# A change to a kernel

A Trainium2 kernel in Tile. Each change is traced through the code before it is run; then its result is given, and at the end why.

## The inputs

From the reference program:

~~~python
D_MODEL = 2048
BATCH = 1
SEQ = 256
DEPTH = 2
GRID_W = 64
CTX_LEN = 256
D_MIX = D_MODEL
SGU_WIDTH = D_MIX // 2
SGU_GROUPS = 8
SGU_GROUP_DIM = SGU_WIDTH // SGU_GROUPS
CHUNK = 128
ATTN_WIDTH = D_MIX - SGU_WIDTH
HEAD_DIM = 128
N_Q_HEADS = ATTN_WIDTH // HEAD_DIM
N_KV_HEADS = 2
KV_WIDTH = N_KV_HEADS * HEAD_DIM
Q_BLOCK = 128
ROPE_THETA = 10000.0
EPS = 1e-6
SPLIT_POINTS = (
    SGU_WIDTH,
    2 * SGU_WIDTH,
    3 * SGU_WIDTH,
    3 * SGU_WIDTH + ATTN_WIDTH,
    3 * SGU_WIDTH + ATTN_WIDTH + KV_WIDTH,
    3 * SGU_WIDTH + ATTN_WIDTH + 2 * KV_WIDTH,
)
KV_START = SPLIT_POINTS[3]
KV_END = SPLIT_POINTS[5]
D_IN = SPLIT_POINTS[5] + ATTN_WIDTH
kernel_name = "hybrid_sgu_gqa_prefix_dit_block"
_drawn_inputs = setup_inputs
def setup_inputs(seed: int = 0) -> dict:
    key = jax.random.key(seed)
    ks = jax.random.split(key, 16)
    f32 = jnp.float32
    nrm = lambda k, shape: jax.random.normal(k, shape, f32)
    return {
        "x": nrm(ks[0], (BATCH, SEQ, D_MODEL)),
        "c": nrm(ks[1], (BATCH, D_MODEL)),
        "ctx": nrm(ks[2], (BATCH, CTX_LEN, D_MODEL)),
        "c_ctx": nrm(ks[3], (D_MODEL,)),
        "norm_w": 1.0 + 0.02 * nrm(ks[4], (DEPTH, D_MODEL)),
        "w_mod": 0.5 * D_MODEL ** -0.5 * nrm(ks[5], (DEPTH, D_MODEL, 3 * D_MODEL)),
        "b_mod": 0.01 * nrm(ks[6], (DEPTH, 3 * D_MODEL)),
        "w_in": D_MODEL ** -0.5 * nrm(ks[7], (DEPTH, D_MODEL, D_IN)),
        "w_sgu": CHUNK ** -0.5 * nrm(ks[8], (DEPTH, SGU_GROUPS, CHUNK, CHUNK)),
        "b_sgu": 1.0 + 0.02 * nrm(ks[9], (DEPTH, SGU_GROUPS, CHUNK)),
        "v_norm_w": 1.0 + 0.02 * nrm(ks[10], (DEPTH, SGU_GROUPS, SGU_GROUP_DIM)),
        "q_norm_w": 1.0 + 0.02 * nrm(ks[11], (DEPTH, HEAD_DIM)),
        "k_norm_w": 1.0 + 0.02 * nrm(ks[12], (DEPTH, HEAD_DIM)),
        "w_out": D_MIX ** -0.5 * nrm(ks[13], (DEPTH, D_MIX, D_MODEL)),
    }
def setup_inputs(seed=0):
    import zlib
    import numpy as np
    out = dict(_drawn_inputs(seed))
    spreads = {}
    factors = {'ctx': 5.516,
     'norm_w': 8.0,
     'b_mod': 6.729,
     'b_sgu': 8.0,
     'v_norm_w': 8.0,
     'q_norm_w': 8.0,
     'k_norm_w': 8.0}
    for name, (base, spread) in spreads.items():
        noise = np.random.default_rng([zlib.crc32(name.encode()), seed]).standard_normal(out[name].shape)
        drawn = base * np.exp(spread * noise) if base else spread * noise
        out[name] = __import__('jax').numpy.asarray(drawn.astype(out[name].dtype))
    for name, factor in factors.items():
        out[name] = (out[name] * factor).astype(out[name].dtype)
    return out
~~~

## The kernel

This version passes the check below. Parts that the changes do not touch are left out, as marked.

~~~python
from contextlib import ExitStack
import concourse.bass as bass
import concourse.tile as tile
from concourse import mybir
from concourse._compat import with_exitstack
F32 = mybir.dt.float32
F32R = mybir.dt.float32r
AF = mybir.ActivationFunctionType
ALU = mybir.AluOpType
AX = mybir.AxisListType
PSUM = bass.MemoryType.PSUM
P = 128
D = 2048
KT = D // P
SEQ = 256
CTX = 256
NTOK = SEQ + CTX
D_IN = 5632
EPS = 1e-6
HD = 128
# ... lines 21 to 30 stand in the diff
def mixer_kernel(ctx: ExitStack, tc: tile.TileContext, a, out):
    nc = tc.nc
    V, S, G, T = nc.vector, nc.scalar, nc.gpsimd, nc.tensor
    cp = ctx.enter_context(tc.tile_pool(name="const", bufs=1))
    u8 = ctx.enter_context(tc.tile_pool(name="u8", bufs=13))
    rawp = ctx.enter_context(tc.tile_pool(name="rawp", bufs=1))
    hlp = ctx.enter_context(tc.tile_pool(name="hlp", bufs=3))
    sp = ctx.enter_context(tc.tile_pool(name="small", bufs=2))
    accp = ctx.enter_context(tc.tile_pool(name="accp", bufs=4, space=PSUM))
    modp = ctx.enter_context(tc.tile_pool(name="modp", bufs=1, space=PSUM))
    msp = ctx.enter_context(tc.tile_pool(name="msp", bufs=3, space=PSUM))
    ctx.enter_context(tc.manual_schedule(engines={getattr(mybir.EngineType, e) for e in ("PE", "SP", "DVE", "Activation")}))
    cnt = [0]
    def nm(s):
        cnt[0] += 1
        return f"{s}_{cnt[0]}"
    def big(shape, dt=F32, s="big"):
        return u8.tile(shape, dt, tag="u8", name=nm(s))
    def ptile(shape, dt, s="pt"):
        return u8.tile(shape, dt, tag="pt", name=nm(s), bufs=2)
    def misc(s="ms"):
        return msp.tile([P, 512], F32, tag="ms", name=nm(s))
    def const(shape, s, dt=F32):
        return cp.tile(shape, dt, tag=s, name=nm(s))
    def small(shape, tag, dt=F32, bufs=None):
# ... lines 56 to 71 stand in the diff
    G.dma_start(out=sel, in_=a["sel"])
    ones = const([P, P], "ones")
    V.memset(ones, 1.0)
    nhalf = const([P, 16], "nhalf")
    V.memset(nhalf, -0.5)
# ... lines 77 to 82 stand in the diff
        L = {"l": l}
        bm = const([P, 3 * KT], f"bm{l}")
        nc.sync.dma_start(out=bm, in_=a["bmt"][l])
# ... lines 86 to 107 stand in the diff
            V.tensor_tensor(out=C, in0=cs[:, 0], in1=wb, op=ALU.mult)
            ws4 = view(w, "p (x h d) -> p x h d", x=2, h=2)
            for h in range(2):
                for n in range(NLAT):
                    V.tensor_tensor(
# ... lines 113 to 162 stand in the diff
        ks = slice(kt0, kt0 + n)
        V.tensor_tensor(out=L["B"][:, ks], in0=shift, in1=bc_s(L["bm"], kt0, n, 2), op=ALU.add)
        V.tensor_tensor(out=L["A"][:, ks], in0=scale, in1=bc_s(L["b1"], kt0, n, 2), op=ALU.add)
        V.tensor_tensor(out=L["A"][:, ks], in0=L["A"][:, ks], in1=bc_s(L["nw"], kt0, n, 2), op=ALU.mult)
    def mod_task(row0, ng, ns, pace, finish):
# ... lines 168 to 204 stand in the diff
                t[1] -= 1
                continue
            try:
                t[1] = (next(t[0]) or 1) - 1
            except StopIteration:
                tasks.remove(t)
    def three(ps, lh, rh, first, last):
        (lhi, llo), (rhi, rlo) = lh, rh
        T.matmul(ps, lhi, rhi, start=first, stop=False)
        T.matmul(ps, lhi, rlo, start=False, stop=False)
        T.matmul(ps, llo, rhi, start=False, stop=last)
    class Job:
        def __init__(self, W, col0, kind, n, operand, evac, order=(0, 1, 2, 3), pre=None, post=None):
            self.W, self.col0, self.kind, self.n = W, col0, kind, n
            self.operand, self.evac, self.order = operand, evac, order
            self.pre, self.post = pre, post
            self.ps = {}
        def units(self, i, pc):
            kt0 = 4 * self.order[i // 2] + 2 * (i % 2)
# ... lines 224 to 227 left out
                        self.ps[tt] = accp.tile([P, 512], F32, tag="acc", name=nm("acc"))
# ... lines 229 to 235 left out
            for fb in range(4):
                if first:
                    self.ps[fb] = accp.tile([P, 512], F32, tag="acc", name=nm("acc"))
                ps = self.ps[fb][:, :self.n]
                fs = slice(fb * P, (fb + 1) * P)
                for k in range(2):
                    three(ps, (pc[0][:, k, fs], pc[1][:, k, fs]), self.operand(kt0 + k),
                          first and k == 0, last and k == 1)
                if last:
# ... lines 245 to 270 stand in the diff
                    j.post()
    def rstd_of(ss, n, mean_n):
        r = small([P, 16], "rs", bufs=12)[:, :n]
        V.tensor_scalar(out=r, in0=ss, scalar1=1.0 / mean_n, scalar2=EPS, op0=ALU.mult, op1=ALU.add)
        G.tensor_tensor(out=r, in0=r, in1=nhalf[:, :n], op=ALU.pow)
        return r
    def bc_last(ap, n, w):
        return view(ap, "p (h o) -> p h o", o=1).broadcast_to([P, n, w])
# ... lines 279 to 294 stand in the diff
        qv = view(q, "p h (x e d) -> p h x e d", x=2, e=2)
        Sv = view(L["S" + key][:, tt], "p (o x e d) -> p o x e d", o=1, x=2, e=2)
# ... lines 297 to 302 stand in the diff
        S.copy(hi, ps)
# ... lines 304 to 353 stand in the diff
            vc = slice(hf * HD, (hf + 1) * HD)
            for c in range(nkt):
                kt_ = k0 // P + c
# ... lines 357 to 411 stand in the diff
        G.dma_start(out=ws, in_=a["wst"][l][:, 4 * hf:4 * hf + 4, :])
        bs = const([P, 4, P], "bs")
        load_bc(view(bs, "p g t -> p (g t)"), view(a["b_sgu"][l, 4 * hf:4 * hf + 4], "g t -> (g t)"))
# ... lines 415 to 426 stand in the diff
                op0=ALU.mult, op1=ALU.add)
            yield 1
    def rows_diag(p1, nt):
        r = rstd_of(p1[:, :nt], nt, D)
        dg = t2([P, 512], "dg")
        for t in range(nt):
            V.tensor_scalar(out=dg[:, t * P:(t + 1) * P], in0=ident, scalar1=r[:, t:t + 1], scalar2=None,
                            op0=ALU.mult)
        return dg
    def rows_bc(dg, nt):
        pb = misc("rsb")
        for t in range(nt):
            ts = slice(t * P, (t + 1) * P)
            T.matmul(pb[:, ts], ones, dg[:, ts], start=True, stop=True)
        return pb[:, :nt * P]
    def rstd_rows(sums, n):
        nt = n // P
        p1 = misc("rs1")
        for t in range(nt):
            T.matmul(p1[:, t:t + 1], sums[:, t * P:(t + 1) * P], ones[:, 0:1], start=True, stop=True)
        return rows_bc(rows_diag(p1, nt), nt)
# ... lines 448 to 528 stand in the diff
        ts = slice(tt * P, (tt + 1) * P)
# ... lines 530 to 537 stand in the diff
        def post():
            spawn(sgu_task(L0, S2[hf], hf, NT))
        return Job(w0, VS0 + 512 * hf, "tok", range(NT), lhs0,
                   lambda tt, ps: sgu_v(L0, S2[hf], hf, NT)(tt, ps), pre=pre, post=post)
    def new_mix(g, mk=big):
        MIX[g] = [mk([P, 4, NTOK], F32R, s=n_) for n_ in ("mh", "ml")]
    def gate_job0(col0, func, buf, g=None, mk=big, pre=None, post=None):
# ... lines 545 to 550 left out
    def mix_task(g, buf, wait):
        yield wait
        new_mix(g)
        for fb in range(4):
            to_mix(buf, MIX[g], fb)
            yield 1
    def mix0(kt, ts=slice(0, NTOK)):
        hi, lo = MIX[kt // 4]
        return hi[:, kt % 4, ts], lo[:, kt % 4, ts]
# ... lines 560 to 566 stand in the diff
                G.dma_start(out=x1[s][i], in_=view(a["xT"][8 * i * P:(8 * i + 8) * P, ts], "(k p) t -> p k t", p=P))
    def resid(L, kt, s, ps):
        xs = x1[s][kt // 8][:, kt % 8, :]
# ... lines 570 to 582 stand in the diff
        gate_job0(U0, GELU, lambda: S2[0]),
        gate_job0(ZA0, SILU, lambda: S2[0]),
        gate_job0(ZB0, SILU, lambda: qa0[0], 2, ptile),
        gate_job0(ZB0 + 512, SILU, lambda: qa0[1], 3),
        sgu_job0(1),
        gate_job0(U0 + 512, GELU, lambda: S2[1]),
# ... lines 589 to 592 left out
    h1 = [None, None]
    qkv1 = {}
    def rhs1(kt):
        return h1[0][kt // 8][:, kt % 8, :], h1[0][2 + kt // 8][:, kt % 8, :]
    def lhs1(kt, tt):
        hh = h1[tt // NLAT]
        ts = slice((tt % NLAT) * P, (tt % NLAT + 1) * P)
        return hh[kt // 8][:, kt % 8, ts], hh[2 + kt // 8][:, kt % 8, ts]
    def q_job1(hf):
        def pre():
            if hf == 0:
                qkv1["q"] = big([P, 2, NLAT, 4, P], s="qa")
        def ev(tt, ps):
            S.copy(view(qkv1["q"][:, hf, tt], "p h d -> p (h d)"), ps)
        return Job(w1, Q0 + 512 * hf, "tok", LAT, lhs1, ev, pre=pre)
    done1, S3, MX = [], [], {}
    def kv_pre1():
# ... lines 610 to 616 stand in the diff
                S3.append(big([P, 2, NLAT, 4, P], s="s2"))
        def post():
            spawn(sgu_task(L1, S3[0][:, hf], hf, NLAT))
        return Job(w1, VS0 + 512 * hf, "tok", LAT, lhs1,
                   lambda tt, ps: sgu_v(L1, S3[0][:, hf], hf, NLAT)(tt, ps), pre=pre, post=post)
    def gate_job1(col0, func, buf, g=None):
        def ev(fb, ps):
            if g is not None and fb == 0:
                assert g < 2 or done1
                t_ = big([P, 2, 4, SEQ], F32R, s="mx")
                MX[g] = (t_[:, 0], t_[:, 1])
            gate_evac(func, buf(), SEQ, None if g is None else MX[g])(fb, ps)
        return Job(w1, col0, "feat", SEQ, rhs1, ev)
    def mix1(kt):
        return MX[kt // 4][0][:, kt % 4, :], MX[kt // 4][1][:, kt % 4, :]
# ... lines 632 to 638 stand in the diff
    for hf in range(2):
        jobs += [sgu_job1(hf), gate_job1(U0 + 512 * hf, GELU, lambda hf=hf: S3[0][:, hf]),
                 gate_job1(ZA0 + 512 * hf, SILU, lambda hf=hf: S3[0][:, hf], hf)]
# ... lines 642 to 647 stand in the diff
    def last_unit(n, s, ts):
        _, i = st.seq[n]
        kt0 = 4 * (2, 3, 0, 1)[i // 2] + 2 * (i % 2)
        pc = st.pcs[n]
        for fb in range(4):
            o_ = pl[s][fb // 2][:, (fb % 2) * SEQ:(fb % 2 + 1) * SEQ]
            fs = slice(fb * P, (fb + 1) * P)
            for k in range(2):
                three(o_, (pc[0][:, k, fs], pc[1][:, k, fs]), mix0(kt0 + k, ts),
                      i == 0 and k == 0 and fb % 2 == 0, i == 7 and k == 1 and fb % 2 == 1)
            if fb % 2:
# ... lines 659 to 685 stand in the diff
        for s, ts in both:
            last_unit(n, s, ts)
    for s, ts in both:
        for n in range(n3 + 8 - NHELD, n3 + 8):
            st.ahead(n, None if s else n3 + 8)
            last_unit(n, s, ts)
        spawn(next_task(s))
# ... lines 693 to 699 stand in the diff
    x, c, ctx, c_ctx = f("x"), f("c"), f("ctx"), f("c_ctx")
    per_part = lambda v, n: np.ascontiguousarray(v.reshape(v.shape[0], n, P).transpose(0, 2, 1))
    ar = {}
    ar["xT"] = np.ascontiguousarray(np.concatenate([x.reshape(SEQ, D), ctx.reshape(CTX, D)], axis=0).T)
    ar["cc"] = np.ascontiguousarray(np.stack([c.reshape(KT, P).T, c_ctx.reshape(KT, P).T], axis=-1))
    ar["w_in"], ar["w_out"] = f("w_in"), f("w_out")
# ... lines 706 to 718 left out
    sel = np.zeros((P, 2), np.float32)
# ... lines 720 to 747 left out
~~~

## The check

Each version is built for the chip and then run in the instruction-level simulator with its race detector on. The run must end, and the outputs must be finite and agree with the reference within bounds. A version can fail by a data race, a semaphore race, a deadlock, NaN or inf, wrong values, a read of memory that it has not written, or a refusal by the build. The simulator fills memory that was never written with NaN and refuses most reads of bytes that still belong to an earlier tile. Tile gives a tile its slot at its first write; tiles of one tag take their slots in the order in which the code first writes them, while other ready work may be reordered; a deadlock over slots is found when the kernel is built.

## Change 1, to the kernel above

~~~diff
--- before.py
+++ after.py
@@ -21,10 +21,12 @@
 NLAT = SEQ // P
 NT = NTOK // P
 NHELD = 3
-PACES = ((2, 2), (1, 2), (2, 3))
-RAWS = {"raww": 4, "rawm": 2}
-WAVE = [{2: (0,), 5: (1,), 8: (2,), 11: (3,), 12: (4,)}, {0: (0,), 3: (1,), 5: (2,), 7: (3,), 9: (4,)},
-        {0: (0,), 2: (1,), 4: (2,), 6: (3,), 7: (4,)}]
+LOOK = 3
+ZONE = (True, False)
+WAVE = ((0, 2, 4, 6), 8, 9)
+AHEAD = {"raww": 3, "rawm": 3}
+MOD_PACE = ((2, 2), (2, 1), (3, 2))
+HEAD_PACE = ((1, 1, 1), (2, 1, 2))
 LAT = (0, 1)
 CTXT = (2, 3)
 @with_exitstack
@@ -56,16 +58,11 @@
         kw = {} if bufs is None else {"bufs": bufs}
         return sp.tile(shape, dt, tag=tag, name=nm(tag), **kw)
     def t2(shape, s, dt=F32):
-        return sp.tile(shape, dt, tag="t2", name=nm(s), bufs=5)
+        return sp.tile(shape, dt, tag="t2", name=nm(s), bufs=4)
     def view(ap, pat, **kw):
         return ap.rearrange(pat, **kw)
     cc = const([P, KT, 2], "cc")
     nc.sync.dma_start(out=cc, in_=a["cc"])
-    xT = []
-    for g in range(4):
-        t_ = big([P, 4, NTOK], s="xT")
-        nc.sync.dma_start(out=t_, in_=view(a["xT"][4 * g * P:(4 * g + 4) * P], "(k p) t -> p k t", p=P))
-        xT.append(t_)
     ident = const([P, P], "ident")
     G.dma_start(out=ident, in_=a["ident"])
     sel = const([P, 2], "sel")
@@ -77,6 +74,12 @@
     sc = view(small([P, 2, 512], "scb", bufs=1), "p s (k c) -> p (s k) c", c=64)[:, :, :32]
     V.memset(sc, 0.0)
     S.activation(sc[:, :, 0:2], cc, AF.Silu)
+    ccs = small([32, P], "ccs", bufs=1)
+    G.dma_start(out=ccs, in_=a["ccr"])
+    S.activation(ccs, ccs, AF.Silu)
+    drp = ctx.enter_context(tc.tile_pool(name="dram", bufs=1, space=bass.MemoryType.DRAM))
+    crow = drp.tile([32, P], F32, tag="crow", name="crow")
+    G.dma_start(out=crow, in_=ccs)
     def load_bc(dst, row):
         nc.sync.dma_start(out=dst, in_=row.partition_broadcast(P))
     def layer_consts(l):
@@ -86,22 +89,26 @@
         nw = const([P, KT], f"nw{l}")
         nc.sync.dma_start(out=nw, in_=a["nwt"][l])
         b1 = const([P, KT], f"b1{l}")
-        V.tensor_scalar(out=b1, in0=bm[:, KT:2 * KT], scalar1=1.0, scalar2=None, op0=ALU.add)
         L["bm"], L["nw"], L["b1"] = bm, nw, b1
         for key in "ABG":
             L[key] = const([P, KT, 2], f"mod{key}{l}")
         return L
-    def layer_consts2(l, L):
+    def layer_consts_done(L):
+        V.tensor_scalar(out=L["b1"], in0=L["bm"][:, KT:2 * KT], scalar1=1.0, scalar2=None, op0=ALU.add)
+    def consts_task(l, L):
         vn = const([P, 8], "vn")
         nc.sync.dma_start(out=vn, in_=a["vnt"][l])
         L["vn"] = vn
         cs = t2([P, 2, 2, HD], "cs")
         nc.sync.dma_start(out=cs, in_=a["cossin"])
-        for key, wname, scl in (("k", "k_norm_w", None), ("q", "q_norm_w", HD ** -0.5)):
+        ws = []
+        for key, wname in (("k", "k_norm_w"), ("q", "q_norm_w")):
             w = const([P, HD], "w" + key)
             load_bc(w, a[wname][l])
-            if scl is not None:
-                V.tensor_scalar(out=w, in0=w, scalar1=scl, scalar2=None, op0=ALU.mult)
+            ws.append(w)
+        yield 8
+        V.tensor_scalar(out=ws[1], in0=ws[1], scalar1=HD ** -0.5, scalar2=None, op0=ALU.mult)
+        for key, w in zip("kq", ws):
             C = const([P, NLAT, HD], "C" + key)
             Sn = const([P, NLAT, HD], "S" + key)
             wb = view(w, "p (o d) -> p o d", o=1).broadcast_to([P, NLAT, HD])
@@ -113,50 +120,53 @@
                         out=view(Sn[:, n], "p (x h d) -> p x h d", x=2, h=2)[:, :, h],
                         in0=view(cs[:, 1, n], "p (x h d) -> p x h d", x=2, h=2)[:, :, h],
                         in1=ws4[:, :, 1 - h], op=ALU.mult)
+                yield 1
             L["w" + key], L["C" + key], L["S" + key] = w, C, Sn
-    def raw2(tag, src):
-        r = rawp.tile([P, 2, 512], F32, tag=tag, name=nm(tag), bufs=RAWS[tag])
-        nc.sync.dma_start(out=r, in_=view(src, "(k p) n -> p k n", p=P))
+    def raw2(src):
+        r = rawp.tile([P, 2, 512], F32, tag="raw", name=nm("raw"), bufs=6)
+        if src is not None:
+            nc.sync.dma_start(out=r, in_=view(src, "(k p) n -> p k n", p=P))
         return r
-    def raw_piece(W, col0, h):
-        return raw2("raww", W[2 * h * P:(2 * h + 2) * P, col0:col0 + 512])
-    def split_piece(rs):
+    def split_piece(rs, at_once):
         n = rs.shape[1]
         hi = hlp.tile([P, 2, 512], F32R, tag="hi", name=nm("hi"))[:, :n]
         lo = hlp.tile([P, 2, 512], F32R, tag="lo", name=nm("lo"))[:, :n]
         S.copy(hi, rs)
-        V.tensor_tensor(out=lo, in0=rs, in1=hi.bitcast(F32), op=ALU.subtract)
+        def rest():
+            V.tensor_tensor(out=lo, in0=rs, in1=hi.bitcast(F32), op=ALU.subtract)
+        if at_once:
+            rest()
+        else:
+            later(0, rest)
         return hi, lo
-    def mod_items(L, kt0, n):
-        st = {}
-        wd = 2 * n * P
-        def load(g):
-            def f():
-                st[g] = [rawp.tile([P, 2, 512], F32, tag="raww", name=nm("raww"), bufs=RAWS["raww"]) for _ in range(2)]
-                for h in range(2):
-                    k0 = (4 * g + 2 * h) * P
-                    for o, c0 in ((0, kt0 * P), (n * P, D + kt0 * P)):
-                        nc.sync.dma_start(
-                            out=st[g][h][:, :, o:o + n * P],
-                            in_=view(a["w_mod0"][k0:k0 + 2 * P, c0:c0 + n * P], "(k p) n -> p k n", p=P))
-            return f
-        def compute(g):
-            def f():
-                if g == 0:
-                    st["ps"] = modp.tile([P, 512], F32, tag="mod", name=nm("mod"))
-                for j in range(4):
-                    T.matmul(st["ps"][32 * j:32 * j + 32, :wd], sc[:, 4 * g + j, :], st[g][j // 2][:, j % 2, :wd],
-                             start=(g == 0), stop=(g == 3))
-                if g == 3:
-                    st["part"] = t2([P, 512], "part")[:, :wd]
-                    V.tensor_copy(st["part"], st["ps"][:, :wd])
-            return f
-        def finish():
+    class ModItems:
+        def __init__(self, L, kt0, n):
+            self.L, self.kt0, self.n, self.wd, self.raw = L, kt0, n, 2 * n * P, {}
+        def load(self, g):
+            kt0, n = self.kt0, self.n
+            self.raw[g] = [raw2(None) for _ in range(2)]
+            for h in range(2):
+                k0 = (4 * g + 2 * h) * P
+                for o, c0 in ((0, kt0 * P), (n * P, D + kt0 * P)):
+                    nc.sync.dma_start(
+                        out=self.raw[g][h][:, :, o:o + n * P],
+                        in_=view(a["w_mod0"][k0:k0 + 2 * P, c0:c0 + n * P], "(k p) n -> p k n", p=P))
+        def compute(self, g):
+            wd = self.wd
+            if g == 0:
+                self.ps = modp.tile([P, 512], F32, tag="mod", name=nm("mod"))
+            for j in range(4):
+                T.matmul(self.ps[32 * j:32 * j + 32, :wd], sc[:, 4 * g + j, :], self.raw[g][j // 2][:, j % 2, :wd],
+                         start=(g == 0), stop=(g == 3))
+            if g == 3:
+                self.part = t2([P, 512], "part")[:, :wd]
+                V.tensor_copy(self.part, self.ps[:, :wd])
+        def finish(self):
+            n = self.n
             p2 = view(misc("ab")[:, 0:8], "p (j c) -> p j c", c=2)
             for j in range(2 * n):
-                T.matmul(p2[:, j, :], st["part"][:, j * P:(j + 1) * P], sel, start=True, stop=True)
-            mod_ab(L, p2[:, :n], p2[:, n:2 * n], kt0, n)
-        return [load(g) for g in range(4)], [compute(g) for g in range(4)], finish
+                T.matmul(p2[:, j, :], self.part[:, j * P:(j + 1) * P], sel, start=True, stop=True)
+            mod_ab(self.L, p2[:, :n], p2[:, n:2 * n], self.kt0, n)
     def bc_s(t_, o, n, ns):
         return view(t_[:, o:o + n], "p (j o) -> p j o", o=1).broadcast_to([P, n, ns])
     def mod_ab(L, shift, scale, kt0, n):
@@ -168,37 +178,43 @@
         part = small([P, 32, 2, 4], "mpart", bufs=1)
         junk = modp.tile([P, 512], F32, tag="mod", name=nm("junk"))
         seq = [(q, g) for q in range(4) for g in range(ng)]
-        def load(q, g):
-            r0 = row0 + 256 * g
-            return raw2("rawm", a["w_modt"][r0:r0 + 256, 512 * q:512 * q + 512])
         rs = []
         for i, (q, g) in enumerate(seq):
-            for j in range(len(rs), min(i + RAWS["rawm"], len(seq))):
-                rs.append(load(*seq[j]))
+            for j in range(len(rs), min(i + AHEAD["rawm"], len(seq))):
+                r0, q0 = row0 + 256 * seq[j][1], 512 * seq[j][0]
+                rs.append(raw2(a["w_modt"][r0:r0 + 256, q0:q0 + 512]))
             if g == 0:
                 scb = small([P, 2, 512], "scb", bufs=1)
-                G.dma_start(out=view(scb, "p s k -> p (s k)"), in_=a["ccr"][q].partition_broadcast(P))
-                S.activation(scb, scb, AF.Silu)
-                yield 4
+                G.dma_start(out=view(scb, "p s k -> p (s k)"),
+                            in_=view(crow[8 * q:8 * q + 8, :], "r k -> (r k)").partition_broadcast(P))
+                yield 5
             for b_ in range(2):
-                yield pace[b_]
+                while ZONE[1] and zone[0]:
+                    yield 1
                 for s_ in range(ns):
                     V.scalar_tensor_tensor(
                         out=junk, in0=rs[i][:, b_, :], scalar=1.0, in1=scb[:, s_, :], op0=ALU.mult, op1=ALU.mult,
                         accum_out=part[:, 2 * g + b_, s_, q:q + 1])
+                yield pace[b_]
         tot = small([P, 32, 2], "mtot", bufs=1)[:, :2 * ng, :ns]
         V.tensor_reduce(out=tot, in_=part[:, :2 * ng, :ns, :], axis=AX.X, op=ALU.add)
         finish(tot)
     def mod_gate(L, ns):
         return lambda tot: V.tensor_tensor(out=L["G"][:, :, 0:ns], in0=tot, in1=bc_s(L["bm"], 2 * KT, KT, ns),
                                            op=ALU.add)
-    def mod_rest(paces):
-        yield from mod_task(0, 8, 2, paces[0], mod_gate(L0, 2))
-        yield from mod_task(D, 16, 2, paces[1], lambda tot: mod_ab(L1, tot[:, :KT], tot[:, KT:], 0, KT))
-        yield from mod_task(3 * D, 8, 1, paces[2], mod_gate(L1, 1))
+    def mod_rest():
+        yield from mod_task(0, 8, 2, MOD_PACE[0], mod_gate(L0, 2))
+        yield from mod_task(D, 16, 2, MOD_PACE[1], lambda tot: mod_ab(L1, tot[:, :KT], tot[:, KT:], 0, KT))
+        yield from mod_task(3 * D, 8, 1, MOD_PACE[2], mod_gate(L1, 1))
     tasks = []
     def spawn(gen, wait=0):
         tasks.append([gen, wait])
+    def later(k, f):
+        def once():
+            f()
+            return
+            yield
+        spawn(once(), k)
     def tick():
         for t in list(tasks):
             if t[1] > 0:
@@ -245,26 +261,31 @@
                     self.evac(fb, ps)
                 if self.n == NTOK or fb % 2:
                     yield
-    LOOK = 2
+    zone = [False]
     class Stream:
         def __init__(self, jobs):
-            self.jobs = jobs
             self.seq = [(j, i) for j in jobs for i in range(8)]
             self.raw, self.pcs, self.nr, self.ns = {}, {}, 0, 0
+        def load_to(self, n):
+            while self.nr < min(n, len(self.seq)):
+                j, i = self.seq[self.nr]
+                k0 = (4 * j.order[i // 2] + 2 * (i % 2)) * P
+                self.raw[self.nr] = raw2(j.W[k0:k0 + 2 * P, j.col0:j.col0 + 512])
+                self.nr += 1
+        def split_to(self, n, at_once=False):
+            while self.ns < min(n, len(self.seq)):
+                self.pcs[self.ns] = split_piece(self.raw[self.ns], at_once)
+                self.ns += 1
         def ahead(self, n, top=None):
-            while self.ns < min(n + LOOK + 1, top or len(self.seq)):
-                while self.nr < min(self.ns + RAWS["raww"], len(self.seq)):
-                    j, i = self.seq[self.nr]
-                    self.raw[self.nr] = raw_piece(j.W, j.col0, 2 * j.order[i // 2] + i % 2)
-                    self.nr += 1
-                self.pcs[self.ns] = split_piece(self.raw[self.ns])
-                self.ns += 1
+            self.split_to(min(n + LOOK, top or len(self.seq)))
+            self.load_to(self.ns + AHEAD["raww"])
         def run(self, first, last):
             for n in range(first, last):
                 self.ahead(n)
                 j, i = self.seq[n]
                 if i == 0 and j.pre:
                     j.pre()
+                zone[0] = i == 7
                 for _ in j.units(i, self.pcs[n]):
                     tick()
                 if i == 7 and j.post:
@@ -279,16 +300,19 @@
     def head_norm(q, n):
         sq = t2([P, 512], "sq")[:, :n * HD]
         S.activation(view(sq, "p (h d) -> p h d", h=n), q, AF.Square)
+        yield 1
         ss = small([P, 16], "ss", bufs=12)[:, :n]
         V.tensor_reduce(out=ss, in_=view(sq, "p (h d) -> p h d", h=n), axis=AX.X, op=ALU.add)
         r = rstd_of(ss, n, HD)
+        yield 1
         V.tensor_tensor(out=q, in0=q, in1=bc_last(r, n, HD), op=ALU.mult)
     def norm_rope(L, key, q, n, tt):
-        head_norm(q, n)
+        yield from head_norm(q, n)
         if tt >= NLAT:
             wb = view(L["w" + key], "p (o d) -> p o d", o=1).broadcast_to([P, n, HD])
             V.tensor_tensor(out=q, in0=q, in1=wb, op=ALU.mult)
             return
+        yield 1
         C = view(L["C" + key][:, tt], "p (o d) -> p o d", o=1).broadcast_to([P, n, HD])
         tm = t2([P, 512], "sq")[:, :n * HD]
         t2v = view(tm, "p (h x e d) -> p h x e d", h=n, x=2, e=2)
@@ -297,6 +321,7 @@
         for e in range(2):
             V.tensor_tensor(out=t2v[:, :, :, e], in0=qv[:, :, :, 1 - e],
                             in1=Sv[:, :, :, e].broadcast_to([P, n, 2, 32]), op=ALU.mult)
+        yield 1
         V.tensor_tensor(out=q, in0=q, in1=C, op=ALU.mult)
         V.tensor_tensor(out=q, in0=q, in1=view(tm, "p (h d) -> p h d", h=n), op=ALU.add)
     def evac_split(hi, lo, ps):
@@ -304,50 +329,59 @@
         V.tensor_tensor(out=lo, in0=ps, in1=hi.bitcast(F32), op=ALU.subtract)
     def attention_task(L, kv, qa, units, done, pace):
         kT = big([P, 2, 2, NTOK], F32R, s="kT")
+        vs = big([P, 2, NT, 256], F32R, s="vs")
         kh = [view(kv[:, tt, 0:256], "p (h d) -> p h d", h=2) for tt in range(NT)]
-        for tt in range(NT):
-            norm_rope(L, "k", kh[tt], 2, tt)
-            yield 2
-        vs = big([P, 2, NT, 256], F32R, s="vs")
-        for tt in range(NT):
+        ready, nk = set(), []
+        def key(tt):
+            S.copy(vs[:, 0, tt], kv[:, tt, 256:])
+            yield from norm_rope(L, "k", kh[tt], 2, tt)
+            V.tensor_tensor(out=vs[:, 1, tt], in0=kv[:, tt, 256:], in1=vs[:, 0, tt].bitcast(F32), op=ALU.subtract)
+            yield 1
             ps = misc("kt")
             for h in range(2):
                 T.transpose(out=ps[:, h * P:(h + 1) * P], in_=kh[tt][:, h, :], identity=ident)
+            yield 1
             ts = slice(tt * P, (tt + 1) * P)
             evac_split(kT[:, 0, :, ts], kT[:, 1, :, ts], view(ps[:, :256], "p (h d) -> p h d", h=2))
-            evac_split(vs[:, 0, tt], vs[:, 1, tt], kv[:, tt, 256:])
-            if tt == 0:
-                norm_rope(L, "q", qa[units[0][0]][:, units[0][1]], 4, units[0][1])
+            nk.append(tt)
+        def query(u):
+            hf, tt = u
+            yield from norm_rope(L, "q", qa[hf][:, tt], 4, tt)
+            ready.add(u)
+        for tt in range(NT):
+            spawn(key(tt))
             yield 1
+        for u in units[:2]:
+            spawn(query(u))
+            yield 2
         pairs = [(hf, tt, pr) for hf, tt in units for pr in range(2)]
-        def queries(hf, tt, pr):
+        heads = [(p_, i) for p_ in pairs for i in range(2)]
+        def turn_queries(hf, tt, pr):
+            assert (hf, tt) in ready
             ps = misc("qt")
             for i in range(2):
                 T.transpose(out=ps[:, i * P:(i + 1) * P], in_=qa[hf][:, tt, 2 * pr + i, :], identity=ident)
             qT = [small([P, 2, P], f"qT{i}", F32R) for i in range(2)]
-            evac_split(qT[0], qT[1], view(ps[:, :256], "p (h d) -> p h d", h=2))
-            return qT
+            return ps, qT
         def keys(tt):
             k0 = 0 if tt < NLAT else SEQ
             return k0, NTOK - k0, (NTOK - k0) // P
         def scores(hf, tt, qT, i):
-            k0, nk, _ = keys(tt)
-            s_ = misc("s")[:, :nk]
+            k0, n, _ = keys(tt)
+            s_ = misc("s")[:, :n]
             three(s_, (qT[0][:, i], qT[1][:, i]), (kT[:, 0, hf, k0:], kT[:, 1, hf, k0:]), True, True)
             nmx = small([P, 1], "nmx", bufs=4)
             V.tensor_reduce(out=nmx, in_=s_, axis=AX.X, op=ALU.max, negate=True)
-            p_ = small([P, 512], "p")[:, :nk]
+            p_ = small([P, 512], "p")[:, :n]
             sm = small([P, 1], "sm", bufs=4)
             S.activation(p_, s_, AF.Exp, bias=nmx, accum_out=sm)
-            V.reciprocal(sm, sm)
-            V.tensor_scalar(out=p_, in0=p_, scalar1=sm, scalar2=None, op0=ALU.mult)
-            return p_
-        def turn(tt, p_, pt, i):
-            _, nk, nkt = keys(tt)
-            tp = misc("tp")
+            return p_, sm
+        def turn(tt, p_):
+            _, n, nkt = keys(tt)
+            tp = misc("tp")[:, :n]
             for c in range(nkt):
                 T.transpose(out=tp[:, c * P:(c + 1) * P], in_=p_[:, c * P:(c + 1) * P], identity=ident)
-            evac_split(pt[:, 0, :nkt, i, :], pt[:, 1, :nkt, i, :], view(tp[:, :nk], "p (c q) -> p c q", c=nkt))
+            return view(tp, "p (c q) -> p c q", c=nkt)
         def values(hf, tt, pr, pt):
             k0, _, nkt = keys(tt)
             o = misc("o")
@@ -357,55 +391,73 @@
                 three(o[:, :256], (vs[:, 0, kt_, vc], vs[:, 1, kt_, vc]),
                       (view(pt[:, 0, c], "p h q -> p (h q)"), view(pt[:, 1, c], "p h q -> p (h q)")),
                       c == 0, c == nkt - 1)
-            S.copy(qa[hf][:, tt, 2 * pr:2 * pr + 2, :], view(o[:, :256], "p (h q) -> p h q", h=2))
+            def out_():
+                S.copy(qa[hf][:, tt, 2 * pr:2 * pr + 2, :], view(o[:, :256], "p (h q) -> p h q", h=2))
+                if (hf, tt, pr) == pairs[-1]:
+                    done.append(True)
+            later(0, out_)
+        while len(nk) < NT or units[0] not in ready:
+            yield 1
+        ps, qT = turn_queries(*pairs[0])
         yield 1
-        qT = queries(*pairs[0])
-        yield 2
-        prev = None
-        for n, (hf, tt, pr) in enumerate(pairs):
-            pt = ptile([P, 2, 4, 2, P], F32R)
-            p0 = scores(hf, tt, qT, 0)
-            if pr == 0 and n + 2 < len(pairs):
-                nh, nt_, _ = pairs[n + 2]
-                norm_rope(L, "q", qa[nh][:, nt_], 4, nt_)
+        evac_split(qT[0], qT[1], view(ps[:, :256], "p (h d) -> p h d", h=2))
+        yield 1
+        nq = tp = None
+        for j in range(len(heads) + 1):
+            if tp is not None:
+                (_, tt_, _), i_ = heads[j - 1]
+                n_ = keys(tt_)[2]
+                evac_split(pt[:, 0, :n_, i_, :], pt[:, 1, :n_, i_, :], tp)
+            while ZONE[0] and zone[0] and j < len(heads):
+                yield 1
+            if j < len(heads):
+                pair, i = heads[j]
+                hf, tt, pr = pair
+                p_, sm = scores(hf, tt, qT, i)
+                if i == 0 and pr == 0 and (hf, tt) != units[0]:
+                    u = units.index((hf, tt)) + 1
+                    if u < len(units):
+                        spawn(query(units[u]))
             yield pace[0]
-            if prev:
-                turn(*prev[1])
+            if j and heads[j - 1][1] == 1:
+                values(*heads[j - 1][0], pt)
+            if j == len(heads):
+                break
+            V.reciprocal(sm, sm)
+            V.tensor_scalar(out=p_, in0=p_, scalar1=sm, scalar2=None, op0=ALU.mult)
+            if i == 1 and j + 1 < len(heads):
+                nq = turn_queries(*heads[j + 1][0])
             yield pace[1]
-            p1 = scores(hf, tt, qT, 1)
-            if n + 1 < len(pairs):
-                qT = queries(*pairs[n + 1])
+            if i == 0:
+                pt = ptile([P, 2, 4, 2, P], F32R)
+            tp = turn(tt, p_)
+            if nq is not None:
+                qT, ps = nq[1], nq[0]
+                evac_split(qT[0], qT[1], view(ps[:, :256], "p (h d) -> p h d", h=2))
+                nq = None
             yield pace[2]
-            turn(tt, p0, pt, 0)
-            if prev:
-                values(*prev[0])
-            yield pace[3]
-            prev = ((hf, tt, pr, pt), (tt, p1, pt, 1))
-        yield 1
-        turn(*prev[1])
-        yield 2
-        values(*prev[0])
-        done.append(True)
     def gate_evac(func, buf, ntok, mix=None):
         def f(fb, ps):
             t_ = t2([P, 512], "act")[:, :ntok]
             S.activation(t_, ps, func)
             b = buf[:, :, fb, :]
-            V.tensor_tensor(out=b, in0=b, in1=view(t_, "p (n q) -> p n q", q=P), op=ALU.mult)
-            if mix is not None:
-                to_mix(buf, mix, fb)
+            def mul():
+                V.tensor_tensor(out=b, in0=b, in1=view(t_, "p (n q) -> p n q", q=P), op=ALU.mult)
+                if mix is not None:
+                    later(0, lambda: to_mix(buf, mix, fb))
+            later(0, mul)
         return f
     def to_mix(buf, mix, fb):
         b = buf[:, :, fb, :]
         h_ = view(mix[0][:, fb], "p (n q) -> p n q", q=P)
         S.copy(h_, b)
-        V.tensor_tensor(out=view(mix[1][:, fb], "p (n q) -> p n q", q=P), in0=b, in1=h_.bitcast(F32),
-                        op=ALU.subtract)
+        later(0, lambda: V.tensor_tensor(out=view(mix[1][:, fb], "p (n q) -> p n q", q=P), in0=b,
+                                         in1=h_.bitcast(F32), op=ALU.subtract))
     def sgu_v(L, buf, hf, nt):
         def f(tt, ps):
             b = buf[:, tt]
             S.activation(b, view(ps, "p (g d) -> p g d", g=4), AF.Gelu_apprx_tanh)
-            head_norm(b, 4)
+            spawn(head_norm(b, 4))
         return f
     def sgu_consts(l, hf):
         ws = const([P, 4, P], "ws")
@@ -415,12 +467,13 @@
         return ws, bs
     def sgu_task(L, buf, hf, nt):
         ws, bs = sgu_consts(L["l"], hf)
-        yield 5
+        yield 6
         for g in range(4):
             gg = 4 * hf + g
             ps = misc("sg")[:, :nt * P]
             for tt in range(nt):
                 T.matmul(ps[:, tt * P:(tt + 1) * P], buf[:, tt, g, :], ws[:, g, :], start=True, stop=True)
+            yield 1
             V.scalar_tensor_tensor(
                 out=buf[:, :, g, :], in0=view(ps, "p (n q) -> p n q", q=P), scalar=L["vn"][:, gg:gg + 1],
                 in1=view(bs[:, g, :], "p (o q) -> p o q", o=1).broadcast_to([P, nt, P]),
@@ -448,81 +501,138 @@
     def add_square(acc, xs, first):
         if first:
             S.activation(acc, xs, AF.Square)
-            return
+            return lambda: None
         q_ = t2([P, 512], "q2")[:, :xs.shape[-1]]
         S.activation(q_, xs, AF.Square)
-        V.tensor_tensor(out=acc, in0=acc, in1=q_, op=ALU.add)
+        return lambda: V.tensor_tensor(out=acc, in0=acc, in1=q_, op=ALU.add)
     def modulate(L, kt, stream, xs, rb, hi, lo):
         sl = slice(stream, stream + 1)
         t_ = t2([P, 512], "hm")[:, :xs.shape[-1]]
         V.scalar_tensor_tensor(out=t_, in0=xs, scalar=L["A"][:, kt, sl], in1=rb, op0=ALU.mult, op1=ALU.mult)
         S.activation(hi, t_, AF.Identity, bias=L["B"][:, kt, sl])
-        V.scalar_tensor_tensor(out=lo, in0=t_, scalar=L["B"][:, kt, sl], in1=hi.bitcast(F32),
-                               op0=ALU.add, op1=ALU.subtract)
+        return lambda: V.scalar_tensor_tensor(out=lo, in0=t_, scalar=L["B"][:, kt, sl], in1=hi.bitcast(F32),
+                                              op0=ALU.add, op1=ALU.subtract)
     U0, VS0, ZA0, Q0, KV0, ZB0 = 0, 1024, 2048, 3072, 4096, 4608
     LATS, CTXS = slice(0, SEQ), slice(SEQ, NTOK)
     L0 = layer_consts(0)
     GROUPS = [(0,), (1,)] + [(k, k + 1) for k in range(2, KT, 2)]
-    mods = [mod_items(L0, g[0], len(g)) for g in GROUPS]
-    for g in range(3):
-        mods[0][0][g]()
-    sums0 = t2([P, 512], "sums")
+    mods = [ModItems(L0, g[0], len(g)) for g in GROUPS]
+    mseq = [(m, g) for m in mods for g in range(4)]
+    mpos = [0]
+    def mod_load():
+        if mpos[0] < len(mseq):
+            m, g = mseq[mpos[0]]
+            m.load(g)
+            mpos[0] += 1
+    def mod_step(m, g):
+        m.compute(g)
+        mod_load()
+    xT = []
+    def load_xT(g):
+        t_ = big([P, 4, NTOK], s="xT")
+        nc.sync.dma_start(out=t_, in_=view(a["xT"][4 * g * P:(4 * g + 4) * P], "(k p) t -> p k t", p=P))
+        xT.append(t_)
+    for g in range(4):
+        load_xT(g)
+    mod_load()
+    mod_load()
+    sums0 = small([P, 512], "sums", bufs=1)
+    add = lambda: None
     for kt in range(KT):
-        add_square(sums0, xT[kt // 4][:, kt % 4, :], kt == 0)
-    rb0 = t2([P, 512], "rb")
-    S.copy(rb0, rstd_rows(sums0, NTOK))
-    for g in range(4):
-        if g == 3:
-            mods[0][0][g]()
-        mods[0][1][g]()
-    mods[0][2]()
+        nxt = add_square(sums0, xT[kt // 4][:, kt % 4, :], kt == 0)
+        add()
+        add = nxt
+    add()
+    layer_consts_done(L0)
     H = [None] * KT
     kv0 = big([P, NT, 512], s="kv")
     qa0 = [big([P, NT, 4, P], s="qa") for _ in range(2)]
     dst0 = [(KV0, kv0)] + [(Q0 + 512 * i, view(qa0[i], "p n h d -> p n (h d)")) for i in range(2)]
-    hg = None
-    for gi, grp in enumerate(GROUPS):
-        n = len(grp)
-        for kt in grp:
+    wraw, wpcs = {}, {}
+    def load_w(gi, ci):
+        if gi < len(GROUPS):
+            k0, n = GROUPS[gi][0] * P, len(GROUPS[gi])
+            if ci == 0:
+                wraw[gi] = big([P, 4, 512], s="raw")
+            r = raw2(None) if ci == 2 else wraw[gi][:, 2 * ci:2 * ci + 2, :]
+            wraw[gi, ci] = r[:, :n, :]
+            nc.sync.dma_start(out=r[:, :n, :], in_=view(a["w_in"][0, k0:k0 + n * P, dst0[ci][0]:dst0[ci][0] + 512],
+                                                        "(k p) n -> p k n", p=P))
+    def split_w(gi, ci, at_once=False):
+        if gi < len(GROUPS):
+            wpcs[gi, ci] = split_piece(wraw[gi, ci], at_once)
+    def rows_h(gi):
+        if gi == len(GROUPS):
+            return []
+        for kt in GROUPS[gi]:
             if kt % 4 == 0:
-                hg = (big([P, 4, NTOK], F32R, s="hh"), big([P, 4, NTOK], F32R, s="hl"))
+                hg[:] = [big([P, 4, NTOK], F32R, s="hh"), big([P, 4, NTOK], F32R, s="hl")]
             H[kt] = (hg[0][:, kt % 4, :], hg[1][:, kt % 4, :])
-            for s, ts in ((0, LATS), (1, CTXS)):
-                modulate(L0, kt, s, xT[kt // 4][:, kt % 4, ts], rb0[:, ts], H[kt][0][:, ts], H[kt][1][:, ts])
-        pcs = []
-        r = big([P, 4, 512], s="raw")
-        for ci, (c0, _) in enumerate(dst0):
-            if ci == 2:
-                r = rawp.tile([P, 2, 512], F32, tag="rawm", name=nm("rawm"), bufs=RAWS["rawm"])
-            rs = r[:, 2 * (ci % 2):2 * (ci % 2) + n, :]
-            nc.sync.dma_start(
-                out=rs, in_=view(a["w_in"][0, grp[0] * P:(grp[0] + n) * P, c0:c0 + 512], "(k p) n -> p k n", p=P))
-            pcs.append(split_piece(rs))
-        nxt = mods[gi + 1] if gi + 1 < len(GROUPS) else None
-        if nxt:
-            for f in nxt[0]:
-                f()
-        sched = WAVE[min(gi, len(WAVE) - 1)]
-        for u in range(3 * NT + 1):
-            if nxt:
-                for f in sched.get(u, ()):
-                    (nxt[2] if f == 4 else nxt[1][f])()
-            if u == 3 * NT:
-                break
-            ci, tt = divmod(u, NT)
-            dst = dst0[ci][1]
-            ps = accp.tile([P, 512], F32, tag="acc", name=nm("acc"))
-            ts = slice(tt * P, (tt + 1) * P)
-            for kk, kt in enumerate(grp):
-                three(ps, (H[kt][0][:, ts], H[kt][1][:, ts]), (pcs[ci][0][:, kk, :], pcs[ci][1][:, kk, :]),
-                      kk == 0, kk == n - 1)
+        def step(s, ts):
+            rest = [modulate(L0, kt, s, xT[kt // 4][:, kt % 4, ts], rb0[:, ts], H[kt][0][:, ts], H[kt][1][:, ts])
+                    for kt in GROUPS[gi]]
+            later(0, lambda: [f() for f in rest])
+        return [lambda: step(0, LATS), lambda: step(1, CTXS)]
+    hg = []
+    for ci in range(3):
+        load_w(0, ci)
+    rb0 = small([P, 512], "rb", bufs=1)
+    mod_step(mods[0], 0)
+    mod_step(mods[0], 1)
+    S.copy(rb0, rstd_rows(sums0, NTOK))
+    mod_step(mods[0], 2)
+    mod_step(mods[0], 3)
+    mods[0].finish()
+    for f in rows_h(0):
+        f()
+    split_w(0, 0)
+    tick()
+    split_w(0, 1, True)
+    def group_unit(gi, ci, tt):
+        grp = GROUPS[gi]
+        dst = dst0[ci][1]
+        ps = accp.tile([P, 512], F32, tag="acc", name=nm("acc"))
+        ts = slice(tt * P, (tt + 1) * P)
+        pc = wpcs[gi, ci]
+        for kk, kt in enumerate(grp):
+            three(ps, (H[kt][0][:, ts], H[kt][1][:, ts]), (pc[0][:, kk, :], pc[1][:, kk, :]),
+                  kk == 0, kk == len(grp) - 1)
+        if gi == 0:
+            later(0, lambda: S.copy(dst[:, tt], ps))
+        else:
+            later(0, lambda: V.tensor_tensor(out=dst[:, tt], in0=ps, in1=dst[:, tt], op=ALU.add))
+    def run_groups():
+        for gi in range(len(GROUPS)):
+            nxt = mods[gi + 1] if gi + 1 < len(GROUPS) else None
+            make = []
+            for u in range(3 * NT):
+                if nxt and u in WAVE[0]:
+                    mod_step(nxt, WAVE[0].index(u))
+                if nxt and u == WAVE[1]:
+                    nxt.finish()
+                    make = rows_h(gi + 1)
+                if make and u >= WAVE[2]:
+                    make.pop(0)()
+                if u in (1, 3, 5):
+                    load_w(gi + 1, u // 2)
+                if u in (1, 5, 9):
+                    split_w(gi + (u > 4), (2, 0, 1)[u // 4])
+                if not nxt:
+                    if u == 1:
+                        st.load_to(4)
+                    if u in (5, 9):
+                        st.split_to(u // 4)
+                    if u == 6:
+                        spawn(attention_task(L0, kv0, qa0, [(hf, tt) for hf in range(2) for tt in range(NT)], done0,
+                                             HEAD_PACE[0]))
+                group_unit(gi, *divmod(u, NT))
+                tick()
             if gi == 0:
-                S.copy(dst[:, tt], ps)
-            else:
-                V.tensor_tensor(out=dst[:, tt], in0=ps, in1=dst[:, tt], op=ALU.add)
-        if gi == 2:
-            layer_consts2(0, L0)
-            L1 = layer_consts(1)
+                spawn(consts_task(0, L0))
+                L1.update(layer_consts(1))
+            if gi == 2:
+                layer_consts_done(L1)
+    L1 = {}
     def rhs0(kt):
         return H[kt]
     def lhs0(kt, tt):
@@ -530,8 +640,6 @@
         return H[kt][0][:, ts], H[kt][1][:, ts]
     w0 = a["w_in"][0]
     S2, MIX, done0 = [None, None], {}, []
-    spawn(attention_task(L0, kv0, qa0, [(hf, tt) for hf in range(2) for tt in range(NT)], done0, (1, 1, 1, 2)))
-    spawn(mod_rest(PACES))
     def sgu_job0(hf):
         def pre():
             S2[hf] = big([P, NT, 4, P], s="s2")
@@ -560,7 +668,7 @@
     x1 = [[None, None], [None, None]]
     sums1 = []
     def load_x1():
-        sums1.append(view(t2([P, 512], "sums1"), "p (s t) -> p s t", s=2))
+        sums1.append(view(small([P, 512], "sums", bufs=1), "p (s t) -> p s t", s=2))
         for s, ts in ((0, LATS), (1, CTXS)):
             for i in range(2):
                 x1[s][i] = big([P, 8, SEQ], s="x1")
@@ -570,13 +678,14 @@
         V.scalar_tensor_tensor(out=xs, in0=ps, scalar=L["G"][:, kt, s:s + 1], in1=xs, op0=ALU.mult, op1=ALU.add)
         return xs
     def resid_sq(kt, s, ps):
-        add_square(sums1[0][:, s], resid(L0, kt, s, ps), kt == 0)
+        xs = resid(L0, kt, s, ps)
+        later(0, lambda: later(0, add_square(sums1[0][:, s], xs, kt == 0)))
     def out_job0(cn):
         def ev(fb, ps):
             for s, ts in ((0, LATS), (1, CTXS)):
                 resid_sq(4 * cn + fb, s, ps[:, ts])
         return Job(a["w_out"][0], 512 * cn, "feat", NTOK, mix0, ev, order=(2, 3, 0, 1),
-                   post=(lambda: layer_consts2(1, L1)) if cn == 0 else None)
+                   post=(lambda: spawn(consts_task(1, L1))) if cn == 0 else None)
     GELU, SILU = AF.Gelu_apprx_tanh, AF.Silu
     jobs = [
         sgu_job0(0),
@@ -610,7 +719,7 @@
         qkv1["kv"] = big([P, NT, 512], s="kv")
     def kv_post1():
         q = qkv1["q"]
-        spawn(attention_task(L1, qkv1["kv"], [q[:, 0], q[:, 1]], [(hf, tt) for hf in range(2) for tt in LAT], done1, (2, 1, 2, 3)))
+        spawn(attention_task(L1, qkv1["kv"], [q[:, 0], q[:, 1]], [(hf, tt) for hf in range(2) for tt in LAT], done1, HEAD_PACE[1]))
     def sgu_job1(hf):
         def pre():
             if hf == 0:
@@ -632,7 +741,8 @@
     def out_job1(cn):
         def ev(fb, ps):
             kt = 4 * cn + fb
-            nc.sync.dma_start(out=out[kt * P:(kt + 1) * P, :], in_=resid(L1, kt, 0, ps))
+            xs = resid(L1, kt, 0, ps)
+            later(0, lambda: nc.sync.dma_start(out=out[kt * P:(kt + 1) * P, :], in_=xs))
         return Job(a["w_out"][1], 512 * cn, "feat", SEQ, mix1, ev)
     jobs += [q_job1(0), q_job1(1), Job(w1, KV0, "tok", range(NT), lhs1,
                                       lambda tt, ps: S.copy(qkv1["kv"][:, tt], ps), pre=kv_pre1, post=kv_post1)]
@@ -642,6 +752,8 @@
     jobs += [gate_job1(ZB0 + 512 * hf, SILU, lambda hf=hf: qkv1["q"][:, hf], 2 + hf) for hf in range(2)]
     jobs += [out_job1(cn) for cn in range(4)]
     st = Stream(jobs)
+    run_groups()
+    spawn(mod_rest())
     n3 = 8 * 11
     st.run(0, n3)
     pl = [[accp.tile([P, 512], F32, tag="acc", name=nm("acc")) for _ in range(2)] for _ in range(2)]
@@ -659,27 +771,37 @@
                 tick()
     def next_task(s):
         if s:
-            yield 8
+            yield 6
         for fb in range(4):
             resid_sq(12 + fb, s, pl[s][fb // 2][:, (fb % 2) * SEQ:(fb % 2 + 1) * SEQ])
-        yield 6 if s else 2
+            if s or fb % 2:
+                yield 1
+        yield 3
         p1 = misc("rs1")
         for t in range(NLAT):
             T.matmul(p1[:, t:t + 1], sums1[0][:, s, t * P:(t + 1) * P], ones[:, 0:1], start=True, stop=True)
+        yield 1
         dg = rows_diag(p1, NLAT)
-        yield 2
-        rb = t2([P, 512], "rb1")[:, :SEQ]
+        yield 1
+        if s == 0:
+            rb1.append(small([P, 512], "rb", bufs=1))
+        rb = rb1[0][:, s * SEQ:(s + 1) * SEQ]
         S.copy(rb, rows_bc(dg, NLAT))
         hs = [None] * 4
-        h1[s] = hs
+        rest = lambda: None
         for kt in range(KT):
             if kt % 8 == 0:
                 hs[kt // 8] = big([P, 8, SEQ], F32R, s="h1")
                 hs[2 + kt // 8] = big([P, 8, SEQ], F32R, s="h1")
-            modulate(L1, kt, s, x1[s][kt // 8][:, kt % 8, :], rb, hs[kt // 8][:, kt % 8, :],
-                     hs[2 + kt // 8][:, kt % 8, :])
+            nxt = modulate(L1, kt, s, x1[s][kt // 8][:, kt % 8, :], rb, hs[kt // 8][:, kt % 8, :],
+                           hs[2 + kt // 8][:, kt % 8, :])
+            rest()
+            rest = nxt
             if kt > 1:
+                h1[s] = hs
                 yield 1
+        rest()
+    rb1 = []
     both = ((0, LATS), (1, CTXS))
     for n in range(n3, n3 + 8 - NHELD):
         st.ahead(n)
@@ -693,7 +815,8 @@
     while h1[0] is None:
         tick()
     st.run(n3 + 8, len(st.seq))
-    assert not tasks
+    while tasks:
+        tick()
 def _layout(inputs):
     import numpy as np
     f = lambda k: np.ascontiguousarray(inputs[k])
~~~

### Trace

1. Hunks in order.
- Constants: `LOOK`, `ZONE`, `WAVE`, `AHEAD`, `MOD_PACE` and `HEAD_PACE` replace the old paces.
- Tag `t2` drops from 5 to 4 buffers. The xT loads move. `ccs` and a DRAM tile `crow` are added.
- `layer_consts_done` and `consts_task` replace `layer_consts2`.
- One tag `raw` (6 buffers) replaces `raww` and `rawm`. `split_piece` may defer `lo`.
- `ModItems` replaces closures. `mod_task` reads `crow`, has new paces and waits on `zone`.
- `later`, `Stream.load_to` and `split_to` are new, and `run` sets `zone[0] = i == 7`.
- Attention is rebuilt as key, query and head steps. Gates, residuals and squares defer their tails.
- `run_groups` replaces the group loop. `sums` and `rb` go to tags of one buffer. `mod_rest` is spawned after the groups.
- `next_task` is re-paced, `h1[s]` is set later, and the end drains tasks.

2. `later(0, f)`: `once` contains a `yield`, so it is a generator. `tick` walks `list(tasks)`, so something spawned before a tick runs in it and something spawned inside waits one tick. `f()` then runs and the task is removed. Closed.

3. Tags `hi` and `lo`, 3 slots: does a split overwrite a piece still in use? In a group, `(gi,2)` is split at u=1 over `(gi-1,2)`, finished at u=11. `(gi+1,0)` at u=5 replaces `(gi,0)`, finished at u=3. `(gi+1,1)` at u=9 replaces `(gi,1)`, finished at u=7. In the last group stream pieces 0 and 1 take u=5 and u=9, and piece 2 follows in `ahead(0)`. Later, piece n+2 replaces n-1. Closed.

4. Tag `raw`, 6 slots. In the groups at most four modulation tiles and one `w` tile are live (5). In the stream, `ahead(n)` leaves n+2 with its `lo` deferred and n+3 to n+5 loaded, 4 in all; `mod_task` holds up to 3, giving 7. Can the seventh load block for ever? It waits for `lo` of n+2 on the vector engine. That queue earlier holds only reads of modulation tiles loaded before the blocked one: `rs[i]` is loaded two iterations before its use, or before a `yield 5` at the start. No cycle follows. Closed.

5. Tag `u8`, 13 slots. At gi=6, u=9: xT[3], six H tiles, kv, two qa and one `raw` are 11; two H tiles make 13. At the last group eight H, kv, two qa, kT and vs make 13. `S2[0]` is first written in unit 7, after the key tasks have finished with kv. Closed.

6. Attention. Number the ticks from 1 at the first `st.run` tick. The spawn at u=6 gives its first step at tick -5. The keys end at tick 3 and query 0 at tick 4. Heads start at tick 7, three ticks each. Units 7, 15 and 23 set the zone at ticks 29-32, 61-64 and 93-96, costing two ticks each. Head index 32 comes at tick 109 and `done` about 111. The gate `ZB0` evacuates in unit 31, ticks 125-128. A later query has about twelve ticks and needs about five, so `assert (hf, tt) in ready` holds. `pt` is replaced only after `values` of the previous pair. Closed.

7. One-buffer tags. `rb0` is last read in `rows_h(8)` and `rb1` comes much later. `sums0` is done before `sums1`. `scb` is rewritten by `mod_task`, which is spawned after `run_groups`, when all uses of `sc` have been issued. Closed.

8. `mod_rest` writes `L0["G"]`, then `L1["A"]` and `L1["B"]`, then `L1["G"]`. Who guarantees that these are written before their readers are traced? Nothing waits on the task; only pacing places the writes. `yield k` costs exactly k ticks, since `t[1] = (next(t[0]) or 1) - 1`.
- First call: ng=8, four q, pace (2,2). 4·5 + 32·4 = 148 ticks, starting at tick 1, so tick 149 at the earliest.
- Second call: ng=16, pace (2,1). 4·5 + 64·3 = 212 ticks, so `mod_ab(L1, ...)` is reached at tick 361 at the earliest, with no zone delay.

9. How many ticks does `st.run(0, n3)` give? n3 = 88. Feature jobs with `self.n == NTOK` yield once per `fb`, 4 per unit. The yield of a token unit is among the left-out lines; its loop is over `tt`, 4 trips for `range(NT)`, each issuing the six 512-column matmuls that a feature `fb` issues, so one yield per trip is the natural reading. That gives 88·4 = 352 ticks. The old pacing needed 144 + 208 = 352, which fits this count with the following `last_unit` ticks as margin.

10. `L0["G"]` is first needed by `resid_sq` when the first output job ends. Eight input jobs precede it, so that is near tick 288; about tick 149 plus at most four per zone is earlier. Closed.

11. Can the second call use the `last_unit` ticks after 352? Before every multiply stands `while ZONE[1] and zone[0]: yield 1`, and `ZONE[1]` is False.
Correction to steps 1 and 8: `ZONE = (True, False)`, so `ZONE[1] and zone[0]` is False at once, and the zone never delays `mod_task`. Only attention obeys `ZONE[0]`. The finish is therefore tick 361 exactly, under the count of step 9.

12. Ticks up to the reader. After tick 352 the first `last_unit` loop runs 8-3 = 5 units, two streams, two ticks each: 20, to 372. The held units for s=0 add 3·2 = 6, to 378, and only then `spawn(next_task(0))`. Its first step is at 379; it must pass the two residual yields, `yield 3` and the row steps before `modulate(L1, ...)`, about tick 386. `L1["A"]` and `L1["B"]` are written at 361, about 25 ticks before. If token units yielded more often the margin would only grow. Closed.

13. `L1["G"]`: third call 4·5 + 32·5 = 180 ticks, so tick 541. Its reader is `resid(L1, ...)` in the first `out_job1`. Before it come two q jobs, the kv job, two sgu jobs and six gate jobs: 11 jobs. The q and sgu jobs over `LAT` and the gate jobs give at least 2 ticks per unit, and kv 4: 10·16 + 32 = 192 ticks, plus the first output job's seven units. Starting near 384 plus the ticks of `next_task`, the read is near 600, after 541. Closed.

14. Does attention of layer 1 finish before `assert g < 2 or done1`? Zone stays True after unit 87, but this task is spawned by `kv_post1`, and `run` clears the flag at the next unit. It has 4 units, 16 heads at pace (2,1,2), 5 ticks each: 80 plus a start of about 12 and up to 4 per zone. A half-rate job's zone lasts 2 ticks. Readers: six jobs (two sgu, four gates) of 16 ticks give 96 to their end, and the assert falls at the last unit of the next job, `ZB0`, tick about 111. Heads begin near tick 13; sixteen heads end near 93, and zone waits of at most two ticks over six zones give at most 105, with `values` and `later` following two to three ticks on, at most 108. Tight, but before 111. Closed.

15. Tag `t2`, 4 slots. `cs` lives through `consts_task`, `part` from u=6 to u=8, and a two-row `modulate` holds two `hm` tiles until the next tick. That is 4 at most. In the output job `cs` plus deferred `q2` tiles: `add_square` runs one tick after `resid`, two tiles per `fb`, released by adds one tick later; in-order vector work frees them. Closed.

16. `crow` is written by `G.dma_start(out=crow, in_=ccs)` and read by another Pool DMA. The Trainium skill's DMA page says the queue does not order them and a semaphore wait is needed; `crow` is a pool tile, so the dependency is tracked and the wait generated. Row `8q..8q+8` is 1024 values, matching `[2, 512]`, with `ccr` now loaded as `[32, P]`; the layout lines are left out, and a total of 4096 values fits both forms. Closed.

17. Riskiest is the paced `L1["A"]` read: written at tick 361, read near 386. The layer-1 `done1` margin in step 14 is next, then `t2` at 4 slots. No fault has been established. The forecast is a pass, with doubt over these pacing margins.

Verdict before the run: it passes the check (chance of passing: 69 in 100).

### Result

The version passed the check.

## Why change 1 passed

A near version deadlocked:

~~~text
DeadlockException: Deadlock detected!
Tile ws_1646_9019 (needed by I-9020, InstDMACopy from kernel.py::457) is waiting for a slot of tag 'ws' of pool 'const' (bufs=1); all of that tag's slots are held by ws_1455_7980.
Tile scb_1364_7514 (needed by I-7515, InstDMACopy from kernel.py::187) is waiting for a slot of tag 'scb' of pool 'small' (bufs=1); all of that tag's slots are held by scb_1213_6575.
Tile q2_1273_7048 (needed by I-7049, InstActivation from kernel.py::499) is waiting for a slot of tag 't2' of pool 'small' (bufs=4); all of that tag's slots are held by hm_1269_7038, q2_1270_7042, q2_1271_7044, q2_1272_7046.
[cut]
~~~

From that version to this one:

~~~diff
--- before.py
+++ after.py
@@ -23,7 +23,8 @@
 NHELD = 3
 LOOK = 3
+ZONE = (True, False)
 WAVE = ((0, 2, 4, 6), 8, 9)
 AHEAD = {"raww": 3, "rawm": 3}
-MOD_PACE = ((2, 2), (2, 1), (4, 4))
+MOD_PACE = ((2, 2), (2, 1), (3, 2))
 HEAD_PACE = ((1, 1, 1), (2, 1, 2))
 LAT = (0, 1)
@@ -189,4 +190,6 @@
                 yield 5
             for b_ in range(2):
+                while ZONE[1] and zone[0]:
+                    yield 1
                 for s_ in range(ns):
                     V.scalar_tensor_tensor(
@@ -259,4 +262,5 @@
                 if self.n == NTOK or fb % 2:
                     yield
+    zone = [False]
     class Stream:
         def __init__(self, jobs):
@@ -282,4 +286,5 @@
                 if i == 0 and j.pre:
                     j.pre()
+                zone[0] = i == 7
                 for _ in j.units(i, self.pcs[n]):
                     tick()
@@ -404,4 +409,6 @@
                 n_ = keys(tt_)[2]
                 evac_split(pt[:, 0, :n_, i_, :], pt[:, 1, :n_, i_, :], tp)
+            while ZONE[0] and zone[0] and j < len(heads):
+                yield 1
             if j < len(heads):
                 pair, i = heads[j]
@@ -768,5 +775,7 @@
         for fb in range(4):
             resid_sq(12 + fb, s, pl[s][fb // 2][:, (fb % 2) * SEQ:(fb % 2 + 1) * SEQ])
-        yield 4
+            if s or fb % 2:
+                yield 1
+        yield 3
         p1 = misc("rs1")
         for t in range(NLAT):
~~~

The weakest place is tag `t2`, now `bufs=4`, where `next_task(1)` squares residuals while `next_task(0)` modulates.

`resid_sq` defers `add_square`, which writes a `q2` tile and defers the add that frees it by a further tick. In the near version all four `resid_sq` calls of a stream ran in one step. On the next tick four `q2` tiles were written with no add between them, while one `hm` still awaited its deferred `rest()`. That makes five tiles for four slots. The message fits: `hm_1269` and `q2_1270` to `q2_1272` hold the tag, `q2_1273` waits, and ids 7042, 7044, 7046, 7048 leave no room for an add. The frees come on a later tick, where the next `modulate` first asks the vector engine for another `hm`; by tag order that comes after `q2_1273`. The `scb` and `ws` waits are likely consequences.

`if s or fb % 2: yield 1` prevents this. For `s=1` one square starts per tick, so at most two `q2` and one `hm` are live after each square. For `s=0` two start per tick, at most four `q2`, before any `hm` of `next_task`. The deciding rule, slots taken at first write in code order, comes from the stated Tile behaviour and the message.

On a chip. No chip run of this version is shown, and a pass in the simulator leaves that open.

The trace in hindsight. The forecast was right, but the deciding risk was not traced. Step 12 uses the "two residual yields" only to count ticks; step 15 checks `t2` in the groups and the output jobs, never in `next_task`, where `hm` and `q2` meet.

Step 15 also closes on "in-order vector work frees them". In the near version in-order vector work is likely what blocked the frees, behind the next `hm` write. Its "4 at most" is a loose bound: `part` is read at u=8 and `hm` first written at u=9, so `cs` and two `hm` make 3.

The other counts recount correctly: 148, 361, 386, 541, and `done0` at 111. Step 9 rested on left-out token units and step 16 on a left-out layout. The pass settles the pacing doubts of steps 13 and 14 in the simulator.

To carry over. When frees are deferred to later ticks and a tag loses a slot, count the tag's live tiles over every pair of tasks that overlap, including one step that starts several deferred writers at once.
